# A change to a kernel

A Trainium2 kernel in raw Bass. Each change is traced through the code before it is run; then its result is given, and at the end why.

## The inputs

From the reference program:

~~~python
D_MODEL = 1024
BATCH = 1
SEQ = 512
DEPTH = 1
CHUNK = 64
HEAD_DIM = 64
A_HEADS = 4
IDX_HEADS = 4
IDX_DIM = 64
TOPK_MAX = 256
A_QBLOCK = 64
B_HEADS = 4
B_PREV_CHUNKS = 8
B_REL_PAST = 256
B_REL_FUTURE = CHUNK - 1
B_REL_SIZE = B_REL_PAST + B_REL_FUTURE + 1
C_HEADS = 4
C_KV_HEADS = 2
WINDOW = 128
C_PREV_CHUNKS = WINDOW // CHUNK - 1
D_HEADS = 4
SB_QBLOCK = 128
T5_BUCKETS = 32
T5_MAX_DIST = 128
T5_HEADS = A_HEADS + C_HEADS
N_BRANCH = 4
BRANCH_WIDTH = 4 * HEAD_DIM
D_FF = -(-(8 * D_MODEL) // (3 * 256)) * 256
ALPHA = (2 * DEPTH) ** 0.25
BETA = (8 * DEPTH) ** -0.25
LN_EPS = 1e-5
NEG_INF = -1e30
IN_WIDTH = sum(IN_SIZES)
kernel_name = 'hybrid_chunk_streaming_block'
_drawn_inputs = setup_inputs
def setup_inputs(seed: int = 0) -> dict:
    key = jax.random.key(seed)
    ks = jax.random.split(key, 14)
    def nrm(k, shape, scale):
        return jax.random.normal(k, shape, jnp.float32) * scale
    return {
        'x': nrm(ks[0], (BATCH, SEQ, D_MODEL), 1.0),
        'w_in': nrm(ks[1], (DEPTH, D_MODEL, IN_WIDTH), D_MODEL ** -0.5),
        'rel_bias_b': nrm(ks[2], (DEPTH, B_REL_SIZE, B_HEADS), 0.5),
        'sinks_c': nrm(ks[3], (DEPTH, C_HEADS), 1.0),
        'w_branch': nrm(ks[4], (DEPTH, N_BRANCH, BRANCH_WIDTH, D_MODEL), BETA * BRANCH_WIDTH ** -0.5),
        'w_out': nrm(ks[5], (DEPTH, D_MODEL, D_MODEL), BETA * D_MODEL ** -0.5),
        'ln_mix_g': 1.0 + nrm(ks[6], (DEPTH, D_MODEL), 0.02),
        'ln_mix_b': nrm(ks[7], (DEPTH, D_MODEL), 0.02),
        'w_ffn_in': nrm(ks[8], (DEPTH, D_MODEL, 2 * D_FF), D_MODEL ** -0.5),
        'w_ffn_out': nrm(ks[9], (DEPTH, D_FF, D_MODEL), BETA * D_FF ** -0.5),
        'ln_ffn_g': 1.0 + nrm(ks[10], (DEPTH, D_MODEL), 0.02),
        'ln_ffn_b': nrm(ks[11], (DEPTH, D_MODEL), 0.02),
        't5_table': nrm(ks[12], (T5_BUCKETS, T5_HEADS), 0.5),
    }
def setup_inputs(seed=0):
    import zlib
    import numpy as np
    out = dict(_drawn_inputs(seed))
    spreads = {}
    factors = {'rel_bias_b': 5.977,
     'sinks_c': 22.656,
     'ln_mix_b': 2.751,
     'ln_ffn_g': 8.556,
     'ln_ffn_b': 8.278,
     't5_table': 3.354}
    for name, (base, spread) in spreads.items():
        noise = np.random.default_rng([zlib.crc32(name.encode()), seed]).standard_normal(out[name].shape)
        drawn = base * np.exp(spread * noise) if base else spread * noise
        out[name] = jnp.asarray(drawn.astype(out[name].dtype))
    for name, factor in factors.items():
        out[name] = (out[name] * factor).astype(out[name].dtype)
    return out
~~~

## The kernel

This version passes the check below. Parts that the changes do not touch are left out, as marked.

~~~python
from contextlib import ExitStack
import concourse.bass as bass
from concourse import mybir
SEQ, D_MODEL = 512, 1024
P = 128
HEAD = 64
HEADS = 4
D_FF = 2816
ALPHA = 2.0 ** 0.25
LN_EPS = 1e-5
TOPK = 128
NEG = -1e30
TAKEN = -3e38
SCALE = HEAD ** -0.5
UNSCALE = 1.0 / SCALE
T5_HALF, T5_EXACT = 16, 8
REL_PAST, REL_FUTURE = 256, 63
CHUNK_LEN = 64
# ... lines 19 to 21 left out
CW = CHUNK_COLS // KT
# ... lines 23 to 44 left out
UNITS = ([("I", h, INDEX_SLOT + h // 2) for h in range(4)] + [("D", h, 6 + 2 * h) for h in range(4)]
         + [("B", h, 13 + h) for h in range(4)] + [("C", h, 18 + i) for i, h in enumerate((0, 2, 1, 3))]
         + [("A", h, s) for h, s in enumerate((24, 25, 26, 29))])
UNIT_AT = {s: n for n, (kind, _, s) in enumerate(UNITS) if kind != "I"}
# ... lines 49 to 56 left out
def score_place(kind, r):
    if kind == "C":
        return [(0, 0, 0, 128), (0, 128, 0, 256), (1, 0, 128, 256), (1, 256, 256, 256)][r]
    return [(1, 384, 0, 128), (2, 0, 0, 256), (1, 0, 0, 384), (0, 0, 0, 512)][r]
# ... lines 61 to 86 left out
def d_before(n):
    return sum(k == "D" for k, _, _ in UNITS[:n])
# ... lines 89 to 106 left out
def layer_program(nc, stream, xT, x, t5T, relR, sinks, g1c, b1c, g1, b1, g2, b2, out):
    f32, f32r, bf16 = mybir.dt.float32, mybir.dt.float32r, mybir.dt.bfloat16
    ACT, ALU, AX = mybir.ActivationFunctionType, mybir.AluOpType, mybir.AxisListType
    K = 1024
    base = -(-nc.sbuf_base // 32) * 32
    def at(name, offset, shape, dt):
        return nc.alloc_sbuf_tensor_at(name, shape, dt, offset=base + int(offset))
    x_hi = at("x_hi", 0, [P, KT, SEQ], f32r)
    x_lo = at("x_lo", 16 * K, [P, KT, SEQ], f32r)
# ... lines 116 to 118 left out
    R = 80 * K
# ... lines 120 to 122 left out
    qk = {"A": at("qk_a", R, [P, 4, SEQ], f32), "B": at("qk_b", R + 8 * K, [P, 4, SEQ], f32),
          "C": at("qk_c", R + 16 * K, [P, 3, SEQ], f32), "I": at("qk_i", R + 22 * K, [P, 3, SEQ], f32),
          "D": at("qk_d", R + 28 * K, [P, 4, SEQ], f32)}
    y = at("y", R + 22 * K, [P, KT, SEQ], f32)
    va = {"A": at("v_a", R + 38 * K, [P, TOK, 256], f32), "B": at("v_b", R + 42 * K, [P, TOK, 256], f32),
          "D": at("v_d", R + 46 * K, [P, TOK, 256], f32), "C": at("v_c", R + 50 * K, [P, TOK, CVW], f32)}
    bias = {"A": at("bias_a", R + 53 * K, [P, HEADS, 512], f32),
            "B": at("bias_b", R + 61 * K, [P, HEADS, 512], f32),
            "C": at("bias_c", R + 69 * K, [P, HEADS, 256], f32)}
    probs = at("probs", R + 73 * K, [P, 1280], f32)
    cv = at("cv", R + 73 * K, [P, SEQ], f32)
    probsT = at("probsT", R + 78 * K, [P, 1280], f32)
    pT_hi = at("pT_hi", R + 78 * K, [P, 1280], f32r)
    pT_lo, v_odd, o_sum = {}, {}, {}
    for kinds, first, summed in (("D", R + 88 * K, R + 95 * K), ("B", R + 28 * K, R + 46 * K), ("CA", R + 61 * K, R + 46 * K)):
        for kind in kinds:
            pT_lo[kind] = at(f"pT_lo_{kind}", first, [P, 1280], f32r)
            v_odd[kind] = at(f"v_stack_{kind}1", first + 5 * K, [P, TOK, P], f32r)
            o_sum[kind] = at(f"o_sum_{kind}", summed, [P, SEQ], f32)
    sel = at("sel", R + 83 * K, [P, 1280], f32)
    y_hi = at("y_hi", R + 38 * K, [P, KT, SEQ], f32r)
    y_lo = at("y_lo", R + 54 * K, [P, KT, SEQ], f32r)
    h_hi = at("h_hi", R, [P, FT, SEQ], f32r)
    h_lo = at("h_lo", R + 44 * K, [P, FT, SEQ], f32r)
    xraw = at("xraw", R + 88 * K, [P, KT, SEQ], f32)
    gates = at("gates", R + 88 * K, [P, KT, SEQ], f32)
    resid = at("resid", R + 88 * K, [P, TOK, D_MODEL], f32)
    o_hi = at("o_hi", R + 104 * K, [P, 2, 2, SEQ], f32r)
    o_lo = at("o_lo", R + 112 * K, [P, 2, 2, SEQ], f32r)
    vec_t5 = at("vec_t5", R + 104 * K, [2 * HEADS, 640], f32)
    vec_rel = at("vec_rel", R + 107 * K, [HEADS, 640], f32)
    t5_sb = at("t5_sb", R + 110 * K, [2 * HEADS, 32], f32)
    rel_sb = at("rel_sb", R + 111 * K, [HEADS, REL_PAST + REL_FUTURE + 1], f32)
    ln_g = at("ln_g", R + 104 * K, [P, D_MODEL], f32)
    ln_b = at("ln_b", R + 108 * K, [P, D_MODEL], f32)
    swi = at("swi", R + 112 * K, [P, 2, SEQ], f32)
    result = at("result", 32 * K, [P, TOK, D_MODEL], f32)
# ... lines 160 to 167 stand in the diff
    places, stacks = {}, {}
    for kinds, even_first, odd in (("ID", R + 36 * K, R + 98 * K), ("B", R + 36 * K, R + 22 * K),
                                   ("CA", R + 8 * K, R + 10 * K)):
        for kind in kinds:
            for parity, where in enumerate(((even_first, top, top + 2 * K), (odd, odd + 2 * K, odd + 4 * K))):
                if kind == "I":
                    where = (where[0], R + 42 * K, R + 44 * K)
                for name, w in zip(("q_stack", "k_stack", "k_low"), where):
                    if (name, w) not in stacks:
                        stacks[name, w] = at(f"{name}_{kind}{parity}", w, [P, SEQ], f32r)
                places[kind, parity] = [stacks[name, w] for name, w in zip(("q_stack", "k_stack", "k_low"), where)]
    places["I", 1][1:] = places["I", 0][1:]
    warm = at("warm", top, [P, SEQ], bf16)
    def tiny(name, i, shape):
        return at(name, small + 32 * i, shape, f32)
    sink_bc = tiny("sink_bc", 0, [P, HEADS])
# ... lines 184 to 206 left out
    VL = SEQ + P
    vec_dram = nc.dram_tensor("bias_vectors", (3 * HEADS, VL), f32, kind="Internal").ap()
    ctx = ExitStack()
    with ctx:
        banks = [ctx.enter_context(nc.psum_tensor(f"bank{i}", [P, 512], f32)) for i in range(8)]
        prod, score, obank = banks[0:4], banks[4:7], banks[7]
        def sem(name):
            return ctx.enter_context(nc.semaphore(name))
# ... lines 215 to 226 left out
        pool_step, consts_ready, bias_ready = sem("pool_step"), sem("consts_ready"), sem("bias_ready")
# ... lines 228 to 234 left out
        abs_ready, soft_ready, log_ready, stick_ready = sem("abs_ready"), sem("soft_ready"), sem("log_ready"), sem("stick_ready")
# ... lines 236 to 244 left out
        turned, x1t_ready = sem("turned"), sem("x1t_ready")
        x1_hi_ready, x1_lo_ready, x1_scaled = sem("x1_hi_ready"), sem("x1_lo_ready"), sem("x1_scaled")
        gate_done, up_done = sem("gate_done"), sem("up_done")
        tanh_ready, gated, hidden_ready, h_hi_ready, h_lo_ready = (
            sem("tanh_ready"), sem("gated"), sem("hidden_ready"), sem("h_hi_ready"), sem("h_lo_ready"))
        ffn_done, out_ready, norm_half_ready = sem("ffn_done"), sem("out_ready"), sem("norm_half_ready")
# ... lines 251 to 256 stand in the diff
        def head_rows(kind, h):
            t = qk[kind]
            if kind == "C":
                return t[:, h % 2], t[:, 2], HEAD * (h // 2)
            if kind == "I":
                return t[:, h // 2], t[:, 2], HEAD * (h % 2)
            return t[:, h // 2], t[:, 2 + h // 2], HEAD * (h % 2)
        def stack_rows(kind, h):
            row = head_rows(kind, h)[2]
            return slice(row, row + HEAD), slice(HEAD - row, 2 * HEAD - row)
# ... lines 267 to 273 left out
        def bias_keys(kind, h, width):
            return bias[kind][:, h, 0:width][:, ::-1]
# ... lines 276 to 303 left out
        def _(sp):
            sp.dma_start(xraw[:, 0:1, :], xT[:, 0:1, :]).then_inc(x_loaded[0], 16)
            for i, (k, end) in enumerate(PIECES):
                s = slice(CW * k, CW * end)
# ... lines 308 to 327 left out
        @block.gpsimd
        def _(pool):
            steps = [0]
            def step(ins):
                steps[0] += 1
                ins.then_inc(pool_step, 1)
# ... lines 334 to 349 stand in the diff
            pool.dma_start(rel_sb[:], relR).then_inc(tables_loaded, 16)
            pool.dma_start(sink_bc[:], bass.AP(sinks.tensor, sinks.offset, [[0, P], [1, HEADS]])).then_inc(sink_loaded, 16)
            pool.dma_start(g1_col[:], g1c).then_inc(cols_loaded, 16)
            pool.dma_start(b1_col[:], b1c).then_inc(cols_loaded, 16)
            pool.wait_ge(tables_loaded, 32)
            lo = -(SEQ - 1)
            for a, b, bucket in t5_ranges(lo, P):
                first, end = VL - (b - lo), VL - (a - lo)
                step(pool.tensor_scalar(vec_t5[:, first:end], t5_sb[:, bucket:bucket + 1].to_broadcast([2 * HEADS, b - a]),
                                              UNSCALE, 1.0, ALU.mult, ALU.mult))
            n_rel = REL_PAST + REL_FUTURE + 1
            after = VL - (-REL_PAST - lo + n_rel)
            for a, b, src in ((0, after, rel_sb[:, n_rel - 1:n_rel].to_broadcast([HEADS, after])),
                              (after, after + n_rel, rel_sb[:, ::-1]),
                              (after + n_rel, VL, rel_sb[:, 0:1].to_broadcast([HEADS, VL - after - n_rel]))):
                step(pool.tensor_scalar(vec_rel[:, a:b], src, UNSCALE, 1.0, ALU.mult, ALU.mult))
            step_wait()
            pool.dma_start(vec_dram[0:2 * HEADS], vec_t5[:]).then_inc(vec_stored, 16)
            pool.dma_start(vec_dram[2 * HEADS:], vec_rel[:]).then_inc(vec_stored, 16)
            pool.wait_ge(vec_stored, 32)
            for tile, row, width in ((bias["B"], 2 * HEADS, 512), (bias["C"], HEADS, 256), (bias["A"], 0, 512)):
                first = vec_dram.offset + row * VL + 1
                pool.dma_start(tile[:], bass.AP(vec_dram.tensor, first, [[1, P], [VL, HEADS], [1, width]])).then_inc(bias_loaded, 16)
            pool.wait_ge(bias_loaded, 16 * 3)
            for t in ("A", "B"):
                pool.memset(bias[t][0:CHUNK_LEN, :, 0:CHUNK_LEN], NEG * UNSCALE)
# ... lines 376 to 381 stand in the diff
            pool.dma_start(ln_g[:], bass.AP(g1.tensor, g1.offset, [[0, P], [1, D_MODEL]])).then_inc(ln1_loaded, 16)
            pool.dma_start(ln_b[:], bass.AP(b1.tensor, b1.offset, [[0, P], [1, D_MODEL]])).then_inc(ln1_loaded, 16)
            pool.wait_ge(ln1_loaded, 32)
            def root(tok):
                pool.wait_ge(squares_ready, tok + 1)
                pool.tensor_scalar(var_eps[:, tok:tok + 1], squares[:, tok:tok + 1], 1.0 / D_MODEL, LN_EPS, ALU.mult,
                                   ALU.add).then_inc(var_ready, 1)
# ... lines 389 to 396 left out
            pool.tensor_scalar(ln_g[:], ln_g[:], -0.5, 1.0, ALU.mult, ALU.mult).then_inc(gain_ready, 1)
        @block.scalar
        def _(act):
            steps = [0]
            def step(ins):
                steps[0] += 1
                ins.then_inc(act_step, 1)
            def step_wait():
                act.wait_ge(act_step, steps[0])
            def high(c):
# ... lines 407 to 410 left out
                act.activation(w_hi[:, s, :], raw[:, s, :], ACT.Copy).then_inc(hi_ready, 1)
            def empty_tile(c, j):
# ... lines 413 to 416 left out
                if kind == "G":
                    branch, quarter = what
                    if what == SLOTS[-1][1]:
                        act.activation(probs[:, 512 * j:512 * (j + 1)], src[:], ACT.Tanh, scale=0.5).then_inc(act_emptied, 1)
# ... lines 421 to 426 left out
                    ins = act.activation(gates[:, 2 * quarter + j, :], src[:], ACT.Tanh, scale=0.5)
                elif kind == "W":
                    ins = act.activation(gates[:, j, :], src[:], ACT.Copy)
                elif kind == "N":
                    ins = act.activation(va[what[0].upper()][:, 2 * j:2 * j + 2, :],
                                         src[:].rearrange("p (t n) -> p t n", t=2), ACT.Copy)
                elif what == "cvw":
                    ins = act.activation(cv[:], src[:], ACT.Copy)
                else:
                    dst = {"iq": ("I", j), "aq": ("A", j), "ak": ("A", 2 + j), "bq": ("B", j), "bk": ("B", 2 + j),
                           "dq": ("D", j), "dk": ("D", 2 + j), "cq": ("C", j),
                           "ikck": (("I", 2), ("C", 2))[j]}[what]
                    ins = act.activation(qk[dst[0]][:, dst[1], :], src[:], ACT.Copy)
                ins.then_inc(act_emptied, 1)
            def y_high(k):
                act.wait_ge(merged, 8 * (len(BRANCH_ORDER) - 2) + k + 1)
                act.activation(y_hi[:, k, :], y[:, k, :], ACT.Copy, scale=0.5).then_inc(y_hi_ready, 1)
            def index_relu(n):
                h = UNITS[n][1]
                for b, r in enumerate((3, 2, 1)):
                    act.wait_ge(scores_done, score_banks_before(n) + b + 1)
                    if h:
                        act.wait_ge(index_used, 3 * (h - 1) + b + 1)
                    _, col, _, width = score_place("I", r)
                    act.activation(probs[:, b * 512 + col:b * 512 + col + width], score[b][:, col:col + width],
                                   ACT.Relu, scale=SCALE * 0.5).then_inc(relu_ready, 1)
            def stick_log(n):
                act.wait_ge(pv_done, pv_before(n))
# ... lines 455 to 461 stand in the diff
                    step(act.activation(probsT[:, s], probsT[:, s], ACT.Exp, scale=-1.0))
                for b in range(3):
                    s = slice(b * 512, b * 512 + bank_width("D", b))
                    act.wait_ge(act_step, steps[0] - 2 + b)
                    act.activation(probsT[:, s], probsT[:, s], ACT.Ln, bias=1.0).then_inc(soft_ready, 1)
            def stick_weights(n):
                for b in range(3):
                    s = slice(b * 512, b * 512 + bank_width("D", b))
                    act.wait_ge(log_ready, 3 * d_before(n) + b + 1)
                    last = act.activation(probs[:, s], probs[:, s], ACT.Exp)
                last.then_inc(stick_ready, 1)
            def softmax_exp(n):
                kind, h, _ = UNITS[n]
                act.wait_ge(logits_ready, soft_before(n) + 1)
                for r in (3, 2, 0, 1):
                    b, col, _, width = score_place(kind, r)
                    s = slice(b * 512 + col, b * 512 + col + width)
                    last = act.activation(probs[:, s], probs[:, s], ACT.Exp, bias=neg_max[:, r:r + 1],
                                          accum_out=row_sum[:, r:r + 1])
                if kind == "C":
                    last = act.activation(sink_exp[:], neg_max[:], ACT.Exp, bias=sink_bc[:, h:h + 1])
                last.then_inc(exp_ready, 1)
            def unit_stage2(n):
                kind, h, _ = UNITS[n]
                for b in range(banks_of(kind)):
                    act.wait_ge(stage2_done, stage2_banks_before(n) + b + 1)
                    w = bank_width(kind, b)
                    act.activation(pT_hi[:, b * 512:b * 512 + w], score[b][:, 0:w], ACT.Copy).then_inc(pT_hi_ready, 1)
            def unit_out(n):
# ... lines 491 to 493 left out
                if pv_before(n) == 0:
                    act.wait_ge(bias_ready, 1)
# ... lines 496 to 498 left out
                act.activation(o_sum[kind][0:HEAD, :], obank[HEAD:P, :], ACT.Copy).then_inc(o_part_ready, 1)
            def unit_out_high(n):
# ... lines 501 to 503 left out
                rows = slice(HEAD * (h % 2), HEAD * (h % 2 + 1))
                act.wait_ge(o_sum_ready, pv_before(n) + 1)
                act.activation(o_hi[rows, O_BUF[kind], h // 2, :], o_sum[kind][rows, :], ACT.Copy).then_inc(o_hi_ready, 1)
            def value_high(n):
# ... lines 508 to 514 left out
                act.activation(value_stack(n)[:, :, 0:HEAD], value_head(kind, h), ACT.Copy).then_inc(v_hi_ready, 1)
            def stack_high(n):
                if n is None:
                    return
                kind, h, _ = UNITS[n]
                q, k, _ = head_rows(kind, h)
                rows, others = stack_rows(kind, h)
                q_stack, k_stack, _ = places[kind, n % 2]
                need = {"I": "iq", "D": "dk", "B": "bk", "C": "cq", "A": "ak"}[kind]
                act.wait_ge(act_emptied, emptied_before("act", TILE0[slot_of(need)] + (1 if kind == "I" and h < 2 else 2)))
# ... lines 525 to 531 stand in the diff
                last.then_inc(stack_hi_ready, 1)
            load_values(act, 0)
            act.preload_act_table_set("natural_log_exp_and_others")
            act.wait_ge(x_loaded[0], 16)
            act.activation(x_hi[:, 0, :], xraw[:, 0, :], ACT.Copy).then_inc(x_hi_ready, 1)
            for i, (k, end) in enumerate(PIECES):
                if i == 0:
                    continue
                s = slice(CW * k, CW * end)
                if k in VALUES_AT:
                    act.wait_ge(values_loaded[VALUES_AT[k]], 16)
                    act.activation(values_of(w_hi, VALUES_AT[k]), values_of(raw, VALUES_AT[k]), ACT.Copy).then_inc(values_hi_ready, 1)
                act.wait_ge(first_loaded[i], 16)
                step(act.activation(by_tile(raw, 1)[:, k:end, HEAD:HEAD + HEADS], by_tile(raw, 0)[:, k:end, P:P + HEADS], ACT.Copy))
                step_wait()
                act.activation(w_hi[:, 1, s], raw[:, 1, s], ACT.Copy).then_inc(hi_ready if end == KT else first_hi_ready, 1)
                act.wait_ge(x_loaded[i], 16)
                act.activation(x_hi[:, k:end, :], xraw[:, k:end, :], ACT.Copy).then_inc(x_hi_ready, 1)
            act.wait_ge(raw_loaded[0], 16)
            act.activation(early_hi[:], early_raw[:], ACT.Copy).then_inc(hi_ready, 1)
            empty_tile(0, 0)
            for t in range(1, N_SLOTS):
                before, now = UNIT_AT.get(t - 1), UNIT_AT.get(t)
                kind = UNITS[now][0] if now is not None else None
# ... lines 556 to 559 left out
                if t == INDEX_SLOT - 1:
                    for i, dst, cols in ((0, va["C"][:, :, P:CVW], slice(HEAD, HEAD + HEADS)), (1, va["C"][:, :, 0:P], slice(0, P))):
                        act.wait_ge(small_turned, i + 1)
                        act.activation(dst, score[i][:].rearrange("p (t n) -> p t n", t=TOK)[:, :, cols], ACT.Copy).then_inc(cvw_ready, 1)
# ... lines 564 to 606 left out
            def norm(tok, width=D_MODEL):
                act.wait_ge(rstd_ready, tok + 1)
                v = resid[:, tok, 0:width]
                act.activation(v, v, ACT.Identity, scale=rstd[:, tok:tok + 1], bias=shift[:, tok:tok + 1]).then_inc(norm_ready, 1)
# ... lines 611 to 616 left out
            def x1_high(half, first, end):
                for k in range(first, end):
                    act.wait_ge(x1t_ready, KT * half + k + 1)
                    act.activation(x_hi[:, k, HALF[half]], x1t[:, k, HALF[half]], ACT.Copy).then_inc(x1_hi_ready, 1)
# ... lines 621 to 631 left out
            def high_of(c, s, loads, used, count):
                act.wait_ge(raw_loaded[s], loads * 16)
                act.wait_ge(used, count)
                act.activation(w_hi[:, s, :], raw[:, s, :], ACT.Copy).then_inc(hi_ready, 1)
            def ffn_pair(p, parity, first=False, early=False):
# ... lines 637 to 641 left out
                for j in range(2):
# ... lines 643 to 645 left out
                    act.activation(swi[:, j, :], banks[4 * parity + j][:], ACT.Tanh, scale=0.5).then_inc(tanh_ready, 1)
                high_of(FIN0 + 2 + 2 * p, FIN0 % 2, p + (FIN0 + 2) // 2, gate_done, 2 * p + 2)
                for j in range(2):
                    act.wait_ge(hidden_ready, 2 * p + (j + 1))
                    act.activation(h_hi[:, bass.ds(2 * p + j, 1), :], swi[:, j:j + 1, :], ACT.Copy).then_inc(h_hi_ready, 1)
# ... lines 651 to 657 left out
            for kk in range(2):
                s = slice(D_MODEL * kk, D_MODEL * (kk + 1))
                act.activation(w_hi[:, end, s], raw[:, end, s], ACT.Copy).then_inc(end_hi_ready, 1)
            def root(tok, value, scale, bias):
                one = slice(tok, tok + 1)
                step(act.activation(log_var[:, one], value, ACT.Ln, scale=scale, bias=bias))
                step_wait()
                act.activation(rstd[:, one], log_var[:, one], ACT.Exp, scale=-0.5).then_inc(root_ready, 1)
            act.wait_ge(consts_ready, 1)
# ... lines 667 to 681 left out
            act.activation(rest_var[:], part_squares[:, 1:2], ACT.Identity, scale=1.0 / D_MODEL,
# ... lines 683 to 688 left out
        def _(dve):
            steps = [0]
            def step(ins):
                steps[0] += 1
                ins.then_inc(dve_step, 1)
            def step_wait():
                dve.wait_ge(dve_step, steps[0])
            def low(c, s=None):
                s = c % 2 if s is None else s
                dve.wait_ge(hi_ready, c)
                dve.tensor_tensor(w_lo[:, s, :], raw[:, s, :], w_hi[:, s, :].bitcast(f32), ALU.subtract).then_inc(lo_ready, 1)
            def gate_product(i, c, d):
                dve.wait_ge(tile_done, TILE0[c] + d + 1)
                dve.scalar_tensor_tensor((gates if i else y)[:, d, :], gates[:, d, :], 1.0, prod[(TILE0[c] + d) % 4][:],
                                         ALU.add, ALU.mult).then_inc(dve_emptied, 1)
            def add_branch(i, d):
                dve.wait_ge(dve_emptied, 8 * i + d + 1)
                dve.tensor_tensor(y[:, d, :], y[:, d, :], gates[:, d, :], ALU.add).then_inc(merged, 1)
            def late_gate(d):
                j = d - EARLY
                dve.wait_ge(act_emptied, emptied_before("act", TILE0[N_SLOTS - 1]) + j + 1)
                step(dve.scalar_tensor_tensor(gates[:, d, :], probs[:, 512 * j:512 * (j + 1)], 1.0, gates[:, d, :],
                                              ALU.add, ALU.mult))
                step_wait()
                dve.tensor_tensor(y[:, d, :], y[:, d, :], gates[:, d, :], ALU.add).then_inc(merged, 1)
            def y_low(k):
                dve.wait_ge(y_hi_ready, k + 1)
                dve.scalar_tensor_tensor(y_lo[:, k, :], y[:, k, :], 0.5, y_hi[:, k, :].bitcast(f32), ALU.mult,
                                         ALU.subtract).then_inc(y_lo_ready, 1)
            def stack_low(n):
                if n is None:
                    return
                kind, h, _ = UNITS[n]
                q, k, _ = head_rows(kind, h)
                rows, others = stack_rows(kind, h)
                q_stack, k_stack, k_low = places[kind, n % 2]
                if kind != "I" and (n < HEADS + 2 or n % 2 and UNITS[n - 2][0] != kind and kind != "A"):
# ... lines 726 to 732 stand in the diff
                last.then_inc(stack_lo_ready, 1)
            def index_unit(n):
                h = UNITS[n][1]
                dve.wait_ge(cvw_ready, 1)
                for b, r in enumerate((3, 2, 1)):
                    _, col, _, width = score_place("I", r)
                    s = slice(b * 512 + col, b * 512 + col + width)
                    weight = va["C"][:, r, 2 * HEAD + h:2 * HEAD + h + 1]
                    dve.wait_ge(relu_ready, 3 * h + b + 1)
                    if h == 0:
                        ins = dve.tensor_scalar(sel[:, s], probs[:, s], weight, None, ALU.mult)
                    else:
                        dve.wait_ge(index_used, 3 * (h - 1) + b + 1)
                        ins = dve.scalar_tensor_tensor(sel[:, s], probs[:, s], weight, sel[:, s], ALU.mult, ALU.add)
                    ins.then_inc(index_used, 1)
                if h == HEADS - 1:
                    dve.wait_ge(index_used, 3 * HEADS)
                    for b, r in enumerate((3, 2, 1)):
                        end = b * 512 + P * (r + 1)
                        last = dve.memset(sel[0:CHUNK_LEN, end - CHUNK_LEN:end], NEG)
                    step(last)
                    step_wait()
            def search(first, count):
                for i in range(first, first + count):
                    r = 3 - i % 3
                    b, col, _, width = score_place("I", r)
                    s = slice(b * 512 + col, b * 512 + col + width)
                    step(dve.max(top8[:], sel[:, s]))
                    step_wait()
                    step(dve.match_replace(sel[:, s], top8[:], sel[:, s], TAKEN))
                    step_wait()
            def unit_out(n):
# ... lines 765 to 767 left out
                rows = slice(HEAD * (h % 2), HEAD * (h % 2 + 1))
                dve.wait_ge(o_part_ready, pv_before(n) + 1)
                dve.tensor_tensor(o_sum[kind][rows, :], obank[0:HEAD, :], o_sum[kind][0:HEAD, :], ALU.add).then_inc(o_sum_ready, 1)
            def unit_out_low(n):
# ... lines 772 to 774 left out
                rows = slice(HEAD * (h % 2), HEAD * (h % 2 + 1))
                dve.wait_ge(o_hi_ready, pv_before(n) + 1)
                dve.tensor_tensor(o_lo[rows, O_BUF[kind], h // 2, :], o_sum[kind][rows, :],
                                  o_hi[rows, O_BUF[kind], h // 2, :].bitcast(f32), ALU.subtract).then_inc(o_lo_ready, 1)
            def probs_low(n):
                kind, h, _ = UNITS[n]
                for b in range(banks_of(kind)):
                    s = slice(b * 512, b * 512 + bank_width(kind, b))
                    dve.wait_ge(pT_hi_ready, stage2_banks_before(n) + b + 1)
                    dve.tensor_tensor(pT_lo[kind][:, s], score[b][:, 0:bank_width(kind, b)], pT_hi[:, s].bitcast(f32),
                                      ALU.subtract).then_inc(probsT_ready, 1)
            def value_low(n):
# ... lines 787 to 789 left out
                dve.tensor_tensor(v[:, :, HEAD:P], value_head(kind, h), v[:, :, 0:HEAD].bitcast(f32),
                                  ALU.subtract).then_inc(v_lo_ready, 1)
            def mask_unit(n):
                dve.wait_ge(bias_ready, 1)
                dve.wait_ge(stage2_done, stage2_banks_before(n))
                for r in (3, 2, 1):
                    b, col, _, width = score_place("A", r)
                    s = slice(b * 512 + col, b * 512 + col + width)
                    last = dve.tensor_tensor(probs[:, s], bias_keys("A", UNITS[n][1], width), sel[:, s], ALU.add)
                step(last)
                step_wait()
            def softmax_unit(n, before, t):
                kind, h, _ = UNITS[n]
                first, m = score_banks_before(n), soft_before(n)
                dve.wait_ge(bias_ready, 1)
                if kind == "C":
                    dve.wait_ge(sink_loaded, 16)
                for r in ((0, 1, 2, 3) if kind == "C" else (3, 2, 0, 1)):
                    b, col, _, width = score_place(kind, r)
                    s = slice(b * 512 + col, b * 512 + col + width)
                    added = probs[:, s] if kind == "A" and r else bias_keys(kind, h, width)
                    start = sink_bc[:, h:h + 1] if kind == "C" else TAKEN
                    dve.wait_ge(scores_done, first + b + 1)
                    last = dve.tensor_tensor_reduce(out=probs[:, s], in0=score[b][:, col:col + width], in1=added, scale=SCALE,
                                                    scalar=start, op0=ALU.add, op1=ALU.max, accum_out=row_max[:, r:r + 1])
                step(last)
                step_wait()
                dve.tensor_scalar(neg_max[:], row_max[:], -1.0, None, ALU.mult).then_inc(logits_ready, 1)
# ... lines 818 to 821 left out
                if kind == "C":
                    step(dve.tensor_tensor(row_sum[:], row_sum[:], sink_exp[:], ALU.add))
                    step_wait()
                step(dve.reciprocal(row_inv[:], row_sum[:]))
                step_wait()
                for r in (3, 2, 0, 1):
                    b, col, _, width = score_place(kind, r)
# ... lines 829 to 856 stand in the diff
                if i == 0:
                    dve.wait_ge(values_loaded[0], 16)
                    dve.tensor_copy(values_of(w_hi, 0), values_of(raw, 0)).then_inc(begin_values_ready, 1)
                    dve.wait_ge(first_loaded[0], 16)
                    step(dve.tensor_copy(by_tile(raw, 1)[:, 0:1, HEAD:HEAD + HEADS], by_tile(raw, 0)[:, 0:1, P:P + HEADS]))
                    step_wait()
                    dve.tensor_copy(w_hi[:, 1, s], raw[:, 1, s]).then_inc(begin_hi_ready, 1)
                if k in VALUES_AT:
                    v = VALUES_AT[k]
                    dve.wait_ge(values_hi_ready if v else begin_values_ready, max(v, 1))
                    dve.tensor_tensor(values_of(w_lo, v), values_of(raw, v), values_of(w_hi, v).bitcast(f32),
                                      ALU.subtract).then_inc(values_lo_ready, 1)
# ... lines 869 to 874 left out
                dve.tensor_tensor(w_lo[:, 1, s], raw[:, 1, s], w_hi[:, 1, s].bitcast(f32),
                                  ALU.subtract).then_inc(lo_ready if end == KT else first_lo_ready, 1)
                dve.wait_ge(x_hi_ready, i + 1)
                dve.tensor_tensor(x_lo[:, k:end, :], xraw[:, k:end, :], x_hi[:, k:end, :].bitcast(f32),
                                  ALU.subtract).then_inc(x_lo_ready, 1)
            dve.wait_ge(hi_ready, 2)
            dve.tensor_tensor(early_lo[:], early_raw[:], early_hi[:].bitcast(f32), ALU.subtract).then_inc(lo_ready, 1)
            for t in range(1, N_SLOTS):
                before, now = UNIT_AT.get(t - 1), UNIT_AT.get(t)
                kind = UNITS[now][0] if now is not None else None
# ... lines 885 to 898 left out
                elif kind is None or kind == "D":
# ... lines 900 to 912 left out
                elif kind is None:
                    stack_low(UNIT_AT.get(t + 1))
                    if late(t):
                        search(first_round, 1)
                        probs_low(before)
                        search(first_round + 1, 3)
                        first_round, rounds = first_round + 4, rounds - 4
# ... lines 920 to 927 stand in the diff
                    if kind == "A":
                        mask_unit(now)
                    softmax_unit(now, before, t)
                    unit_out_low(before)
                    value_low(now)
                if branch is None:
# ... lines 934 to 945 left out
                if t == MASK_SLOT:
                    for b, r in enumerate((3, 2, 1)):
                        s = slice(b * 512, b * 512 + P * (r + 1))
                        last = dve.tensor_scalar(sel[:, s], sel[:, s], TAKEN / 2, NEG * UNSCALE, ALU.is_gt, ALU.mult)
                    step(last)
                    step_wait()
# ... lines 952 to 958 left out
            def row_means(done, tok):
                for half in range(2):
                    dve.wait_ge(done, 2 * tok + half + 1)
                    v = resid[:, tok, 512 * half:512 * (half + 1)]
                    step(dve.scalar_tensor_tensor(v, v, ALPHA, banks[2 * tok + half][:], ALU.mult, ALU.add,
                                                  accum_out=sums[:, half, tok:tok + 1]))
                step_wait()
                dve.tensor_scalar(neg_mean[:, tok:tok + 1], sums[:, 0, tok:tok + 1], sums[:, 1, tok:tok + 1], -1.0 / D_MODEL,
                                  ALU.add, ALU.mult).then_inc(mean_ready, 1)
            def refine(n, tok):
                one = slice(tok, tok + 1)
                if n:
                    if tok == TOK - 1:
                        dve.wait_ge(rest_var_ready, 2)
                        step(dve.tensor_tensor(var_eps[:, one], rest_var[:], offset[:, 0:1], ALU.subtract))
# ... lines 974 to 976 left out
                    step_wait()
                dve.wait_ge(root_ready, TOK * n + tok + 1)
                step(dve.scalar_tensor_tensor(newton[:, one], rstd[:, one], var_eps[:, one], rstd[:, one], ALU.mult, ALU.mult))
                step_wait()
                if n:
                    dve.scalar_tensor_tensor(rstd[:, one], newton[:, one], -3.0, rstd[:, one], ALU.add,
                                             ALU.mult).then_inc(rstd_ready, 1)
                    return
                step(dve.tensor_scalar(newton[:, one], newton[:, one], -0.5, 1.5, ALU.mult, ALU.add))
                step_wait()
                step(dve.tensor_tensor(rstd[:, one], rstd[:, one], newton[:, one], ALU.mult))
                step_wait()
                dve.tensor_tensor(shift[:, one], neg_mean[:, one], rstd[:, one], ALU.mult).then_inc(rstd_ready, 1)
            dve.wait_ge(resid_loaded, 16)
            def x1_turned(half):
                for k in range(KT):
                    dve.wait_ge(turned, 4 * half + k // 2 + 1)
                    first = SEQ // 2 * (k % 2)
                    dve.tensor_scalar(x1t[:, k, HALF[half]], banks[4 * half + k // 2][:, first:first + SEQ // 2], g1_col[:, k:k + 1],
                                      b1_col[:, k:k + 1], ALU.mult, ALU.add).then_inc(x1t_ready, 1)
            def x1_low(half, first, end):
                for k in range(first, end):
                    dve.wait_ge(x1_hi_ready, KT * half + k + 1)
                    dve.tensor_tensor(x_lo[:, k, HALF[half]], x1t[:, k, HALF[half]], x_hi[:, k, HALF[half]].bitcast(f32),
                                      ALU.subtract).then_inc(x1_lo_ready, 1)
# ... lines 1002 to 1012 left out
            for half in range(2):
# ... lines 1014 to 1016 left out
                dve.tensor_tensor(w_lo[:, fin, s], raw[:, fin, s], w_hi[:, fin, s].bitcast(f32),
                                  ALU.subtract).then_inc(lo_ready if half else fin_half_ready, 1)
# ... lines 1019 to 1022 left out
            dve.tensor_scalar(v, v, rstd[:, TOK - 1:TOK], shift[:, TOK - 1:TOK], ALU.mult, ALU.add).then_inc(norm_half_ready, 1)
            def ffn_pair(p, parity, first=False, early=False):
# ... lines 1025 to 1028 left out
                for j in range(2):
                    dve.wait_ge(tanh_ready, 2 * p + (j + 1))
                    dve.scalar_tensor_tensor(swi[:, j, :], swi[:, j, :], 1.0, banks[4 * parity + j][:], ALU.add,
                                             ALU.mult).then_inc(gated, 1)
# ... lines 1033 to 1036 left out
                for j in range(2):
                    dve.wait_ge(up_done, 2 * p + (j + 1))
                    dve.wait_ge(gated, 2 * p + (j + 1))
                    dve.scalar_tensor_tensor(swi[:, j, :], swi[:, j, :], 0.5, banks[4 * parity + 2 + j][:], ALU.mult,
                                             ALU.mult).then_inc(hidden_ready, 1)
                for j in range(2):
                    dve.wait_ge(h_hi_ready, 2 * p + (j + 1))
                    dve.tensor_tensor(h_lo[:, bass.ds(2 * p + j, 1), :], swi[:, j:j + 1, :],
                                      h_hi[:, bass.ds(2 * p + j, 1), :].bitcast(f32), ALU.subtract).then_inc(h_lo_ready, 1)
            def scale_rows(tok):
# ... lines 1047 to 1050 left out
                step_wait()
                dve.tensor_tensor(resid[:, tok, :], resid[:, tok, :], ln_b[:], ALU.add).then_inc(x1_scaled, 1)
# ... lines 1053 to 1056 left out
            for kk in range(2):
                s = slice(D_MODEL * kk, D_MODEL * (kk + 1))
                dve.wait_ge(end_hi_ready, kk + 1)
                dve.tensor_tensor(w_lo[:, end, s], raw[:, end, s], w_hi[:, end, s].bitcast(f32), ALU.subtract).then_inc(end_lo_ready, 1)
# ... lines 1061 to 1064 left out
            def finish(tok, s=slice(0, D_MODEL)):
                dve.wait_ge(rstd_ready, TOK + tok + 1)
                step_wait()
                dve.scalar_tensor_tensor(result[:, tok, s], result[:, tok, s], rstd[:, tok:tok + 1], ln_b[:, s],
                                         ALU.mult, ALU.add).then_inc(out_ready, 1)
# ... lines 1070 to 1082 left out
            last = slice(TOK - 1, TOK)
            step(end_sum(0))
            step_wait()
            dve.tensor_scalar(part_mean[:], sums[:, 0, last], -2.0 / D_MODEL, None, ALU.mult).then_inc(part_mean_ready, 1)
# ... lines 1087 to 1089 left out
            dve.tensor_scalar(neg_mean[:, last], sums[:, 0, last], sums[:, 1, last], -1.0 / D_MODEL,
                              ALU.add, ALU.mult).then_inc(mean_ready, 1)
            dve.wait_ge(mean_ready, 2 * TOK)
            dve.wait_ge(part_squares_ready, 1)
            dve.tensor_scalar(offset[:, 1:2], part_squares[:, 0:1], 1.0 / D_MODEL, LN_EPS, ALU.mult, ALU.add).then_inc(part_var_ready, 1)
# ... lines 1095 to 1099 left out
        def _(pe):
# ... lines 1101 to 1121 left out
            def first_chunks():
                tiles = [columns(0, 0, P, CW), columns(1, 0, P, CW), columns(1, P, P, CW)]
# ... lines 1124 to 1154 left out
            def turn_small():
                pe.wait_ge(consts_ready, 1)
                pe.wait_ge(act_emptied, emptied_before("act", TILE0[1] + 1))
                for i, src in enumerate((qk["I"][:, 2, :], cv[:])):
                    for tok in range(TOK):
                        queries = slice(P * tok, P * (tok + 1))
                        ins = pe.transpose(score[i][:, queries], src[:, queries], ident[:])
                    ins.then_inc(small_turned, 1)
            def slot_half(t, half, between=None, hold=1):
                kind, what = SLOTS[t]
                s = t % 2 if t > 2 else None
                if kind == "W":
                    pe.wait_ge(o_lo_ready, HEADS * (BRANCH_ORDER.index(what) + 1))
# ... lines 1168 to 1187 left out
            def unit_scores(n):
                kind, h, _ = UNITS[n]
                q_stack, k_stack, k_low = places[kind, n % 2]
                pe.wait_ge(stack_lo_ready, n + 1)
                if n == 0:
                    pe.wait_ge(cvw_ready, 2)
                elif n <= HEADS:
# ... lines 1195 to 1214 stand in the diff
                order = ((0, 1), (2, 3)) if kind == "C" else ((0,), (1, 3), (2,))
                if kind == "D":
                    pe.wait_ge(stick_ready, d_before(n) + 1)
                else:
                    pe.wait_ge(probs_ready, soft_before(n) + 1)
                for bank_keys in order:
                    for kb in bank_keys:
                        b, col, q0, width = key_place(kind, kb)
                        for r in range(q0 // P, (q0 + width) // P):
                            pb, pcol, k0, _ = score_place(kind, r)
                            p0 = pb * 512 + pcol + P * kb - k0
                            c0 = col + P * r - q0
                            ins = pe.transpose(score[b][:, c0:c0 + P], probs[:, p0:p0 + P], ident[:])
                    ins.then_inc(stage2_done, 1)
            def unit_values(n):
# ... lines 1230 to 1235 left out
                for kb in range(TOK):
                    b, col, q0, width = key_place(kind, kb)
                    for part in (pT_hi, pT_lo[kind]):
                        ins = pe.matmul(obank[:, q0:q0 + width], v[:, kb, :], part[:, b * 512 + col:b * 512 + col + width],
                                        start=kb == 0 and part is pT_hi, stop=kb == TOK - 1 and part is not pT_hi,
                                        skip_group_check=True)
# ... lines 1242 to 1246 left out
            for t in range(2, N_SLOTS):
                before, now = UNIT_AT.get(t - 1), UNIT_AT.get(t)
# ... lines 1249 to 1251 left out
                def units():
                    if now is not None:
                        unit_scores(now)
# ... lines 1255 to 1338 left out
            pe.wait_ge(o_lo_ready, HEADS * len(BRANCH_ORDER))
# ... lines 1340 to 1399 left out
    for c, (kind, what) in enumerate(SLOTS):
# ... lines 1401 to 1439 left out
~~~

## The check

Each version is built for the chip and then run in the instruction-level simulator with its race detector on. The run must end, and the outputs must be finite and agree with the reference within bounds. A version can fail by a data race, a semaphore race, a deadlock, NaN or inf, wrong values, a read of memory that it has not written, or a refusal by the build. The simulator fills memory that was never written with NaN and refuses most reads of bytes that still belong to an earlier tile.

## Change 1, to the kernel above

~~~diff
--- before.py
+++ after.py
@@ -160,8 +160,7 @@
     x1t = at("x1t", R + 72 * K, [P, KT, SEQ], f32)
     M = R + 120 * K
     ident = at("ident", M, [P, P], f32)
-    ident_bf = at("ident_bf", M + 512, [P, P], bf16)
-    not_causal = at("not_causal", M + 768, [P, P], bf16)
+    earlier = at("earlier", R + 116 * K, [P, SEQ], f32)
     small = M + 1024
     v_even = at("v_stack_0", small + 24 * 32, [P, TOK, P], f32r)
     top = small + 24 * 32 + 2048
@@ -251,6 +250,7 @@
         gain_ready, fin_half_ready = sem("gain_ready"), sem("fin_half_ready")
         end_hi_ready, end_lo_ready = sem("end_hi_ready"), sem("end_lo_ready")
         part_mean_ready, end_sum_ready = sem("part_mean_ready"), sem("end_sum_ready")
+        soft_sum_ready, hidden_keys = sem("soft_sum_ready"), sem("hidden_keys")
         part_squares_ready, rest_var_ready = sem("part_squares_ready"), sem("rest_var_ready")
         part_var_ready = sem("part_var_ready")
         block = ctx.enter_context(nc.Block())
@@ -334,16 +334,14 @@
             def step_wait():
                 pool.wait_ge(pool_step, steps[0])
             pool.memset(ident[:], 0.0)
-            pool.memset(ident_bf[:], 0.0)
-            pool.memset(not_causal[:], 0.0)
+            pool.memset(earlier[:], 1.0)
             pool.memset(eps_col[:], LN_EPS)
             step(pool.memset(minus_half[:], -0.5))
             step_wait()
-            for m in (ident, ident_bf):
-                pool.affine_select(out=m[:], in_=m[:], compare_op=ALU.not_equal, fill=1.0, base=0,
-                                   pattern=[[-1, P]], channel_multiplier=1)
-            pool.affine_select(out=not_causal[:], in_=not_causal[:], compare_op=ALU.is_gt, fill=NEG, base=0,
-                               pattern=[[1, P]], channel_multiplier=-1).then_inc(consts_ready, 1)
+            pool.affine_select(out=ident[:], in_=ident[:], compare_op=ALU.not_equal, fill=1.0, base=0,
+                               pattern=[[-1, P]], channel_multiplier=1)
+            pool.affine_select(out=earlier[:, SEQ - P - 1:], in_=earlier[:, SEQ - P - 1:], compare_op=ALU.is_gt, fill=0.0, base=0,
+                               pattern=[[-1, P + 1]], channel_multiplier=1).then_inc(consts_ready, 1)
             pool.wait_ge(x_loaded[-1], 16)
             pool.wait_ge(raw_loaded[0], 16)
             pool.dma_start(t5_sb[:], t5T).then_inc(tables_loaded, 16)
@@ -376,6 +374,17 @@
             pool.memset(bias["C"][0:CHUNK_LEN, :, 0:CHUNK_LEN], NEG * UNSCALE)
             pool.memset(bias["C"][0:CHUNK_LEN, :, 256 - CHUNK_LEN:256], NEG * UNSCALE)
             pool.memset(bias["C"][CHUNK_LEN:P, :, 256 - 2 * CHUNK_LEN:256], NEG * UNSCALE).then_inc(bias_ready, 1)
+            pool.wait_ge(bias_ready, 1)
+            for d in range(HEADS):
+                for b, tiles in enumerate(((3,), (2, 0), (1,))):
+                    first = min(score_place("D", r)[1] + P * r for r in tiles)
+                    blocks = probs[:, 512 * b + first:512 * b + first + P * len(tiles)]
+                    if len(tiles) > 1:
+                        blocks = blocks.rearrange("p (r k) -> p r k", k=P)
+                    pool.wait_ge(soft_sum_ready, 3 * d + b + 1)
+                    pool.affine_select(out=blocks, in_=blocks, compare_op=ALU.is_gt, fill=-NEG, base=0,
+                                       pattern=[[0, len(tiles)], [-1, P]] if len(tiles) > 1 else [[-1, P]],
+                                       channel_multiplier=1).then_inc(hidden_keys, 1)
             pool.wait_ge(merged, 8 * (len(BRANCH_ORDER) - 1))
             pool.dma_start(resid[:], x.rearrange("(t p) n -> p t n", p=P)).then_inc(resid_loaded, 16)
             wait_used(pool, N_SLOTS - 1)
@@ -455,7 +464,7 @@
                 for b in range(3):
                     w = bank_width("D", b)
                     act.wait_ge(scores_done, score_banks_before(n) + b + 1)
-                    act.activation(probsT[:, b * 512:b * 512 + w], score[b][:, 0:w], ACT.Abs, scale=SCALE).then_inc(abs_ready, 1)
+                    act.activation(probsT[:, b * 512:b * 512 + w], score[b][:, 0:w], ACT.Abs).then_inc(abs_ready, 1)
                 for b in range(3):
                     s = slice(b * 512, b * 512 + bank_width("D", b))
                     act.wait_ge(abs_ready, 3 * d_before(n) + b + 1)
@@ -525,7 +534,7 @@
                 if n > 1:
                     act.wait_ge(scores_done, score_banks_before(n - 1))
                     act.wait_ge(stack_lo_ready, n - 1)
-                last = act.activation(q_stack[rows, :], q[rows, :], ACT.Copy)
+                last = act.activation(q_stack[rows, :], q[rows, :], ACT.Copy, scale=SCALE if kind == "D" else 1.0)
                 if new_keys(kind, h):
                     act.activation(k_stack[rows, :], k[rows, :], ACT.Copy)
                     last = act.activation(k_stack[others, :], k[rows, :], ACT.Copy)
@@ -726,7 +735,11 @@
                     dve.wait_ge(scores_done, score_banks_before(n - 1))
                     dve.memset(k_low[others, :].bitcast(f32), 0.0)
                 dve.wait_ge(stack_hi_ready, n + 1)
-                last = dve.tensor_tensor(q_stack[others, :], q[rows, :], q_stack[rows, :].bitcast(f32), ALU.subtract)
+                if kind == "D":
+                    last = dve.scalar_tensor_tensor(q_stack[others, :], q[rows, :], SCALE, q_stack[rows, :].bitcast(f32),
+                                                    ALU.mult, ALU.subtract)
+                else:
+                    last = dve.tensor_tensor(q_stack[others, :], q[rows, :], q_stack[rows, :].bitcast(f32), ALU.subtract)
                 if new_keys(kind, h):
                     for part in (rows, others) if kind == "I" else (rows,):
                         last = dve.tensor_tensor(k_low[part, :], k[rows, :], k_stack[rows, :].bitcast(f32), ALU.subtract)
@@ -829,28 +842,30 @@
                     s = slice(b * 512 + col, b * 512 + col + width)
                     last = dve.tensor_scalar(probs[:, s], probs[:, s], row_inv[:, r:r + 1], None, ALU.mult)
                 last.then_inc(probs_ready, 1)
-            def stick_relu(n):
-                if d_before(n) == 0:
+            def stick_sums(n):
+                d = d_before(n)
+                if d == 0:
                     dve.wait_ge(index_used, 3 * HEADS)
+                    dve.wait_ge(consts_ready, 1)
                 for b in range(3):
                     w = bank_width("D", b)
-                    dve.wait_ge(abs_ready, 3 * d_before(n) + b + 1)
-                    step(dve.tensor_scalar(probs[:, b * 512:b * 512 + w], score[b][:, 0:w], SCALE, 0.0, ALU.mult, ALU.max))
-                step_wait()
+                    whole = slice(b * 512, b * 512 + w)
+                    dve.wait_ge(soft_ready, 3 * d + b + 1)
+                    dve.scalar_tensor_tensor(probs[:, whole], score[b][:, 0:w], 0.0, probsT[:, whole], ALU.max,
+                                             ALU.add).then_inc(soft_sum_ready, 1)
             def stick_scan(n):
                 d = d_before(n)
                 for b, tiles in enumerate(((3,), (2, 0), (1,))):
                     w = bank_width("D", b)
                     whole = slice(b * 512, b * 512 + w)
-                    dve.wait_ge(soft_ready, 3 * d + b + 1)
+                    dve.wait_ge(hidden_keys, 3 * d + b + 1)
                     for r in tiles:
                         _, col, _, width = score_place("D", r)
                         s = slice(b * 512 + col, b * 512 + col + width)
-                        step(dve.tensor_tensor_scan(probsT[:, s][:, ::-1], probs[:, s][:, ::-1], probsT[:, s][:, ::-1], 0.0,
-                                                    ALU.add, ALU.add))
+                        step(dve.tensor_tensor_scan(probsT[:, s][:, ::-1], earlier[:, SEQ - width:][:, ::-1],
+                                                    probs[:, s][:, ::-1], 0.0, ALU.mult, ALU.add))
                     step_wait()
-                    dve.scalar_tensor_tensor(probs[:, whole], score[b][:, 0:w], SCALE, probsT[:, whole], ALU.mult,
-                                             ALU.subtract).then_inc(log_ready, 1)
+                    dve.tensor_tensor(probs[:, whole], score[b][:, 0:w], probsT[:, whole], ALU.subtract).then_inc(log_ready, 1)
             dve.memset(warm[:], 0.0).then_inc(warm_ready, 1)
             for i, (k, end) in enumerate(PIECES):
                 s = slice(CW * k, CW * end)
@@ -920,8 +935,8 @@
                     unit_out(before)
                     unit_out_low(before)
                 elif kind == "D":
-                    stick_relu(now)
                     value_low(now)
+                    stick_sums(now)
                     stick_scan(now)
                     stack_low(UNIT_AT.get(t + 1))
                 else:
@@ -1195,20 +1210,13 @@
                     pe.wait_ge(relu_ready, 3 * n)
                 else:
                     pe.wait_ge(probsT_ready, stage2_banks_before(n))
-                if kind == "D":
-                    pe.wait_ge(consts_ready, 1)
                 order = {"I": ((3,), (2,), (1,)), "C": ((0, 1), (2, 3))}.get(kind, ((3,), (2, 0), (1,)))
                 for tiles in order:
                     for r in tiles:
                         b, col, k0, width = score_place(kind, r)
                         queries, dst = slice(P * r, P * (r + 1)), score[b][:, col:col + width]
-                        pe.matmul(dst, q_stack[:, queries], k_stack[:, k0:k0 + width], start=True, stop=False,
-                                  skip_group_check=kind == "D")
-                        ins = pe.matmul(dst, q_stack[:, queries], k_low[:, k0:k0 + width], start=False, stop=kind != "D",
-                                        skip_group_check=kind == "D")
-                        if kind == "D":
-                            ins = pe.matmul(score[b][:, col + P * r:col + P * (r + 1)], not_causal[:], ident_bf[:], start=False,
-                                            stop=True, skip_group_check=True)
+                        pe.matmul(dst, q_stack[:, queries], k_stack[:, k0:k0 + width], start=True, stop=False)
+                        ins = pe.matmul(dst, q_stack[:, queries], k_low[:, k0:k0 + width], start=False, stop=True)
                     ins.then_inc(scores_done, 1)
             def unit_stage2(n):
                 kind, h, _ = UNITS[n]
~~~

### Trace

1. The hunks in order.
 - Tiles: `ident_bf` and `not_causal` go; `earlier` [P, 512] f32 is placed at R+116K.
 - Semaphores `soft_sum_ready` and `hidden_keys` are added.
 - Pool set-up: memset of `earlier` to 1.0, then an `affine_select` on its columns 383 to 511.
 - Pool after `bias_ready`: 4 x 3 selects in place on `probs`.
 - ACT `stick_log`: `Abs` loses `scale=SCALE`.
 - ACT `stack_high`: the q copy of a D unit takes SCALE.
 - DVE `stack_low`: D takes q*SCALE minus the high part.
 - DVE: `stick_relu` becomes `stick_sums`; the scan uses `earlier`, and the final op loses SCALE.
 - DVE slot order: `value_low` comes before `stick_sums`.
 - PE: the D mask matmul, its `consts_ready` wait and the group-check flags go.

2. Placement of `earlier`. It takes 512*4 = 2 KiB, R+116K to R+118K. `vec_t5` ends at 106.5K, `vec_rel` at 109.5K, `rel_sb` at 112.25K, `swi` at 116K, and `xraw` at 104K. M starts at 120K. The one printed tile that covers it is `o_lo`: R+112K plus 2*2*512*4 = 8 KiB, so its second buffer is 116K to 120K. Is that written while D still scans? `o_lo[rows, O_BUF[kind], h // 2, :]` decides, and the values of `O_BUF` are left out. With D in buffer 0, D writes 112K to 116K. A later kind then writes 116K, on DVE, after the last scan on DVE; those scans are closed by `step_wait` before anything later. With D in buffer 1, the table would be spoilt after the first D head. The printed lines show no failure, but this stays the open point.

3. First write of `earlier`. `pool.memset(earlier[:], 1.0)` stands before `step(pool.memset(minus_half...))` and `step_wait()`. The step is on the last memset, and the select of `earlier` touches the same partitions that the same Q7 core wrote. The Trainium skill's GPSIMD page warns of stale reads where a different core wrote the data; here each core keeps its own 16 partitions. With FIFO per core, the `step_wait()` on the last memset's step covers the earlier memsets too. The last select carries `consts_ready`, and DVE waits for it when `d == 0`. Every byte of the 512 columns is written before the first scan.

4. Legality. The selects are Pool instructions on SBUF only, so the PSUM ban does not apply. `stick_sums` has one PSUM input and one SBUF input; the scan has two SBUF inputs that both start at partition 0. The final `tensor_tensor` takes score from PSUM and `probsT` from SBUF. Each VectorE instruction has at most one PSUM tensor. ACT `Copy` with a scale is already used by `y_high`.

5. Blocks that Pool selects. D places: r=3 bank 0 col 0, r=2 bank 1 col 0, r=0 bank 1 col 384, r=1 bank 2 col 0.
 - b=0: first = 0+384, so columns 384 to 511, the diagonal block of r=3.
 - b=1: min(0+256, 384+0) = 256, so 768 to 1023. The first 128 are r=2's diagonal, the next 128 are r=0's.
 - b=2: first = 128, so 1152 to 1279, r=1's diagonal.
 The select keeps where p - k > 0 and writes 1e30 elsewhere. The removed `not_causal` held NEG where query - key <= 0, so the same strict causality is kept. The pattern `[[0, 2], [-1, 128]]` matches the (r, k) view.

6. Scan arithmetic. Column 383+j of `earlier` is 1 where p > j. For a tile of width w, `earlier[:, SEQ - width:]` puts diagonal key k at column 384+k, so j = k+1. Going from high key to low, state(k) = [p > k+1]*state(k+1) + probs(k).
 - p=0, r=0: all keys hold 1e30 and each state is 1e30.
 - p=5: keys 127 to 5 yield 1e30; at k=4 the factor is [5>5] = 0, so the state restarts at the softplus of key 4; at k=3 the factor is 1.
 - p=0, r=3: column 383 has j=0, [0>0] = 0, so key 383 restarts after the masked block.
 - p=127: key 127 is masked, key 126 has [127>127] = 0 and restarts.
 - Width 128 begins at column 384, inside the table.
 Could 0 times the state give NaN? The state never exceeds about 1e30, so the product is 0.

7. Result for D. relu(z) + ln(1+exp(-|z|)) is the softplus; z minus its inclusive suffix sum gives the log weight, as the old formula did. Masked entries come to about -1e30 and Exp gives 0. Scale: q high is q*0.125 rounded, and q low is `q*SCALE - high`, so hi plus lo carry the factor once. `Abs`, `stick_sums` and the final subtraction all drop SCALE. Other kinds keep scale 1.0 and their own SCALE in the softmax or relu. The values agree.

8. Does `stick_sums` race on `probs`? Bank b waits for `soft_ready >= 3d+b+1`, posted by ACT's Ln. That comes after the Exp, which waited for `abs_ready`, which waited for `scores_done`. `unit_scores` for n>HEADS waits for `probsT_ready` up to the previous unit, so the earlier transposes of `probs` are over. For d=0, `index_used` 12 orders the index reads. `probsT` of bank b is complete when `soft_ready` comes. This closes.

9. Is there a PSUM collision on score? ACT's Abs on bank b is complete before `soft_ready` for b. Its Exp and Ln run on SBUF. PE writes score again only in stage 2, after `stick_ready`, which follows `log_ready`. No overlap is left.

10. Semaphores. DVE raises `soft_sum_ready` once per bank: d=0 gives 1,2,3; d=1 gives 4,5,6; d=3 ends at 12. Pool waits for 3d+b+1 in the same order and raises `hidden_keys` 1 to 12; the scan waits for the same values. Each semaphore has one producer, so no other increment meets a wait. The `hidden_keys` wait also implies that the whole bank's sum is complete, off-diagonal columns included. The scan writes `probsT` after the sum that read it. `step_wait` then stands before the final op rewrites `probs`.

11. Can it hang? Pool reaches the loop after its own bias loads and `bias_ready`, which depend on input loads only. DVE posts all three sums before the scan; Pool needs nothing else from DVE. `value_low(now)` used to stand between relu and the scan; now it comes first, and all three `soft_ready` waits come before the first scan, which is safe since ACT's Lns wait for nothing that this unit's scan posts. ACT's `stick_weights` waits for `log_ready`, after its Lns. Pool afterwards waits for `merged`, which comes later than all D units. No cycle shows.

12. PE. Two matmuls now form a complete group per tile. In bank 1, r=2 finishes before r=0's `start=True`. By the PSUM page of the Trainium skill, such a start clears bits and not data, so r=2 stays intact. The dropped `consts_ready` wait is covered for the transposes' `ident` by `turn_small`, whose `small_turned` feeds `cvw_ready`, awaited at n=0.

13. Weighing. Every printed order, count and value closes. The riskiest new access is the scan's read of `earlier`, which shares bytes with `o_lo`'s second buffer. `dve.wait_ge(consts_ready, 1)` closes its write; safety from D's own `o_lo` rests on the unseen `O_BUF`. The forecast is a pass, with that reserve.

Verdict before the run: it passes the check (chance of passing: 85 in 100).

### Result

The version passed the check. It also gave the right result on a Trainium2 chip.

## Why change 1 passed

A near version failed with a data race:

~~~text
RaceCondition: Serialization hazard (Pool instruction with Q7 core 0 writing SBUF partitions 64-79 then Pool instruction with Q7 core 4 writing SBUF partitions 64-79): the earlier instruction is Pool instruction #60 and engine Pool is only synchronized with Pool instructions through #50 when the current instruction issues; two Q7 cores both reading, or both writing, the same 16 SBUF partitions at the same time can corrupt data and hang the Pool engine (seen on trn2 hardware). Make the Pool engine wait for the earlier instruction's completion before it issues the current one.
Earlier instruction:
[cut]
~~~

From that version to this one:

~~~diff
--- before.py
+++ after.py
@@ -341,6 +341,6 @@
             pool.affine_select(out=ident[:], in_=ident[:], compare_op=ALU.not_equal, fill=1.0, base=0,
                                pattern=[[-1, P]], channel_multiplier=1)
-            pool.affine_select(out=earlier[:, SEQ - P:], in_=earlier[:, SEQ - P:], compare_op=ALU.is_gt, fill=0.0, base=0,
-                               pattern=[[-1, P]], channel_multiplier=1).then_inc(consts_ready, 1)
+            pool.affine_select(out=earlier[:, SEQ - P - 1:], in_=earlier[:, SEQ - P - 1:], compare_op=ALU.is_gt, fill=0.0, base=0,
+                               pattern=[[-1, P + 1]], channel_multiplier=1).then_inc(consts_ready, 1)
             pool.wait_ge(x_loaded[-1], 16)
             pool.wait_ge(raw_loaded[0], 16)
@@ -375,4 +375,5 @@
             pool.memset(bias["C"][0:CHUNK_LEN, :, 256 - CHUNK_LEN:256], NEG * UNSCALE)
             pool.memset(bias["C"][CHUNK_LEN:P, :, 256 - 2 * CHUNK_LEN:256], NEG * UNSCALE).then_inc(bias_ready, 1)
+            pool.wait_ge(bias_ready, 1)
             for d in range(HEADS):
                 for b, tiles in enumerate(((3,), (2, 0), (1,))):
@@ -382,5 +383,5 @@
                         blocks = blocks.rearrange("p (r k) -> p r k", k=P)
                     pool.wait_ge(soft_sum_ready, 3 * d + b + 1)
-                    pool.affine_select(out=blocks, in_=blocks, compare_op=ALU.is_ge, fill=-NEG, base=0,
+                    pool.affine_select(out=blocks, in_=blocks, compare_op=ALU.is_gt, fill=-NEG, base=0,
                                        pattern=[[0, len(tiles)], [-1, P]] if len(tiles) > 1 else [[-1, P]],
                                        channel_multiplier=1).then_inc(hidden_keys, 1)
~~~

The place most easily broken is the first select of the new Pool loop, directly after the bias memsets. The last memset writes `bias["C"][CHUNK_LEN:P, ...]`, which starts at partition 64. By the settled rule, the cores of a Pool compute instruction are counted from the start partition, so its core 0 writes partitions 64-79. The selects on `probs` start at partition 0, so their core 4 writes 64-79. The tiles differ, but the message's rule is about two cores on the same 16 partitions, not about bytes.

`pool.wait_ge(bias_ready, 1)` keeps it right: that memset posts `bias_ready` when it completes. The near version lacks this line, and its message reports that core 0 / core 4 pair on 64-79. The message as printed does not name the instructions, but among the printed Pool compute instructions before the loop only this memset starts at partition 64, so #60 is this memset; by order the later instruction is the first select. `pool.wait_ge(soft_sum_ready, ...)` gives no such order, because `stick_sums` waits for `soft_ready`, `index_used` and `consts_ready`, none of which shows that the memset is over.

Before the change, the next printed Pool wait after the memset was for `merged`, a late point, behind units whose `softmax_unit` waits for `bias_ready`.

The trace in hindsight. The forecast was right. Steps 5, 6 and 10 carry it: the block columns, the restart of the scan and the counts 1 to 12 all recount correctly. The trace left the near version's risk untested: step 3 considers cores only for instructions that start at partition 0, and step 11 treats `bias_ready` as something Pool reaches, without saying that its new wait keeps the memset at partition 64 apart from the selects. Step 13 accordingly ranked another access as riskiest. Step 2 rested on the left-out `O_BUF`; the pass and the right result on a chip settle that doubt for the outputs, since `earlier` evidently served the D heads.

To carry over. When a change adds a Pool compute instruction after another whose operand starts at a different partition, list which Q7 core serves which 16 partitions in each, even for different tiles, and look for a wait on the earlier one's completion between them.
